# A change to a kernel

A Trainium2 kernel in raw Bass. Each change is traced through the code before it is run; then its result is given, and at the end why.

## The inputs

From the reference program:

~~~python
D_MODEL = 1024
BATCH = 1
SEQ = 256
DEPTH = 1
DEC_BATCH = 1
DEC_SEQ = 64
PAST_LEN = 256
CHUNK = 64
Q_BLOCK = 128
A_HEADS = 8
A_DH = 64
A_DV = 2 * A_DH
B_HEADS = 16
B_DH = 64
ROPE_THETA = 500000.0
ROPE_DIMS = A_DH // 4
N_GROUPS = 4
EXP_PER_GROUP = 8
N_EXPERTS = N_GROUPS * EXP_PER_GROUP
TOP_K = 2
D_EXPERT = 256
EPS = 1e-6
NEG_INF = -1e30
A_QW = 2 * A_HEADS * A_DH
A_KW = 2 * A_HEADS * A_DH
A_VW = A_HEADS * A_DV
B_W = B_HEADS * B_DH
IN_COLS = A_QW + A_KW + A_VW + 3 * B_W + 2 * D_MODEL
kernel_name = 'hybrid_diffattn_stickbreak_hmoe_stream_step'
_drawn_inputs = setup_inputs
def setup_inputs(seed: int = 0) -> dict:
    key = jax.random.key(seed)
    ks = jax.random.split(key, 32)
    f32 = jnp.float32
    def nrm(k, shape, scale):
        return jax.random.normal(k, shape, dtype=f32) * scale
    D = D_MODEL
    return {
        'x_prompt': nrm(ks[0], (BATCH, SEQ, D), 1.0),
        'x_sample': nrm(ks[1], (DEC_BATCH, DEC_SEQ, D), 1.0),
        'cache_a_k': nrm(ks[2], (DEPTH, DEC_BATCH, PAST_LEN, 2 * A_HEADS, A_DH), 1.0),
        'cache_a_v': nrm(ks[3], (DEPTH, DEC_BATCH, PAST_LEN, A_HEADS, A_DV), 1.0),
        'cache_b_k': nrm(ks[4], (DEPTH, DEC_BATCH, PAST_LEN, B_HEADS, B_DH), 1.0),
        'cache_b_v': nrm(ks[5], (DEPTH, DEC_BATCH, PAST_LEN, B_HEADS, B_DH), 1.0),
        'c_prompt': nrm(ks[6], (BATCH, D), 1.0),
        'c_sample': nrm(ks[7], (DEC_BATCH, D), 1.0),
        'norm1_g': 1.0 + nrm(ks[8], (DEPTH, D), 0.02),
        'norm2_g': 1.0 + nrm(ks[9], (DEPTH, D), 0.02),
        'w_ada': nrm(ks[10], (DEPTH, D, 6 * D), 0.5 * D ** -0.5),
        'b_ada': nrm(ks[11], (DEPTH, 6 * D), 0.02),
        'w_in': nrm(ks[12], (DEPTH, D, IN_COLS), D ** -0.5),
        'a_qnorm_g': 1.0 + nrm(ks[13], (DEPTH, A_DH), 0.02),
        'a_knorm_g': 1.0 + nrm(ks[14], (DEPTH, A_DH), 0.02),
        'a_lam_q1': nrm(ks[15], (DEPTH, A_DH), 0.1),
        'a_lam_k1': nrm(ks[16], (DEPTH, A_DH), 0.1),
        'a_lam_q2': nrm(ks[17], (DEPTH, A_DH), 0.1),
        'a_lam_k2': nrm(ks[18], (DEPTH, A_DH), 0.1),
        'a_subln_g': 1.0 + nrm(ks[19], (DEPTH, A_DV), 0.02),
        'w_oa': nrm(ks[20], (DEPTH, A_VW, D), A_VW ** -0.5),
        'w_ob': nrm(ks[21], (DEPTH, B_W, D), B_W ** -0.5),
        'w_out': nrm(ks[22], (DEPTH, D, D), D ** -0.5),
        'w_rg': nrm(ks[23], (DEPTH, D, N_GROUPS), D ** -0.5),
        'b_rg': nrm(ks[24], (DEPTH, N_GROUPS), 0.01),
        'w_re': nrm(ks[25], (DEPTH, D, N_EXPERTS), D ** -0.5),
        'b_re': nrm(ks[26], (DEPTH, N_EXPERTS), 0.01),
        'w1': nrm(ks[27], (DEPTH, N_EXPERTS, D, D_EXPERT), D ** -0.5),
        'w3': nrm(ks[28], (DEPTH, N_EXPERTS, D, D_EXPERT), D ** -0.5),
        'w2': nrm(ks[29], (DEPTH, N_EXPERTS, D_EXPERT, D), D_EXPERT ** -0.5),
    }
def setup_inputs(seed=0):
    import zlib
    import numpy as np
    out = dict(_drawn_inputs(seed))
    spreads = {}
    factors = {'cache_b_k': 7.11,
     'cache_b_v': 3.284,
     'norm1_g': 3.039,
     'norm2_g': 6.121,
     'a_qnorm_g': 8.0,
     'a_knorm_g': 2.926,
     'a_lam_q1': 7.977,
     'a_lam_k1': 8.0,
     'a_lam_q2': 8.0,
     'a_lam_k2': 8.0,
     'a_subln_g': 8.0,
     'b_rg': 8.0,
     'b_re': 8.0,
     'cache_a_k': 8.0,
     'cache_a_v': 8.0}
    for name, (base, spread) in spreads.items():
        noise = np.random.default_rng([zlib.crc32(name.encode()), seed]).standard_normal(out[name].shape)
        drawn = base * np.exp(spread * noise) if base else spread * noise
        out[name] = __import__('jax').numpy.asarray(drawn.astype(out[name].dtype))
    for name, factor in factors.items():
        out[name] = (out[name] * factor).astype(out[name].dtype)
    return out
~~~

## The kernel

This version passes the check below. Parts that the changes do not touch are left out, as marked.

~~~python
from contextlib import ExitStack
import numpy as np
import concourse.bass as bass
from concourse import mybir
P = 128
D = 1024
KD = D // P
SEQ, DEC, PAST = 256, 64, 256
TOK = SEQ + DEC
TILES = 3
PADDED = TILES * P
A_HEADS, B_PAIRS = 8, 8
GROUPS, PER_GROUP = 4, 8
EXPERTS = GROUPS * PER_GROUP
PAIRS = EXPERTS // 2
RING = 3
FE = 256
# ... lines 18 to 23 stand in the diff
ADA_COLS = 256
UNIT = 3 * P
MIX_COLS = 256
ALU = mybir.AluOpType
ACT = mybir.ActivationFunctionType
AX = mybir.AxisListType.X
# ... lines 30 to 33 left out
C_ID, C_TRI, C_LT, C_ROPEC, C_ROPES = 0, 128, 256, 384, 432
C_TOK, C_THR, C_W4, C_W8, C_E = 480, 483, 488, 492, 500
C_ALL = 532
def shape_constants():
# ... lines 38 to 48 left out
    c[:, C_ROPES:C_ROPES + 48] = np.concatenate([-sin, sin], 2).reshape(P, 48)
    c[:, C_TOK:C_TOK + 3] = pos
    c[:, C_THR:C_THR + MAX_ROUNDS] = np.arange(MAX_ROUNDS) * SLOTS
    c[:, C_W4:C_W4 + 4] = 4 - np.arange(4)
# ... lines 53 to 59 stand in the diff
    return P if t < 2 else DEC
def build(nc, t_in, t_out):
    g = t_in
    ctx = ExitStack()
    with ctx:
        def sem(name):
            return ctx.enter_context(nc.semaphore(name))
        top = nc.sbuf_base
        end = top + nc.sbuf_bytes_remaining
        def place(name, shape, dt, at):
            assert at + 4 * int(np.prod(shape[1:])) <= end, name
            return nc.alloc_sbuf_tensor_at(name, shape, dt, offset=at)
        cursor = [(top + 31) // 32 * 32]
        def take(name, shape, dt=F32):
            at = cursor[0]
            cursor[0] += (4 * int(np.prod(shape[1:])) + 31) // 32 * 32
            return place(name, shape, dt, at)
        cst = take("cst", [P, C_ALL])
        ident = cst[:, C_ID:C_ID + P]
        tri_neg = cst[:, C_TRI:C_TRI + P]
        before = cst[:, C_LT:C_LT + P]
# ... lines 81 to 84 left out
        lam_rows = take("lam_rows", [P, 4, 64])
        lam_prod = take("lam_prod", [P, 2, 64])
        lam_sum = take("lam_sum", [P, 2])
        lam_exp = take("lam_exp", [P, 2])
        neg_lam = take("neg_lam", [P, 1])
        gqk = take("gqk", [P, 4, 64])
        vec_rows = take("vec_rows", [80, P])
        vec_cols = take("vec_cols", [P, 80])
        c_cols = take("c_cols", [P, KD, 32])
        lam_end = cursor[0]
        subln = take("subln", [P, 1])
        c_sig = take("c_sig", [80, P])
        mod = take("mod", [P, 48, 2])
        gain1 = take("gain1", [P, KD, 2])
# ... lines 99 to 105 left out
        x_sb = take("x_sb", [P, TILES, D])
        xnT = take("xnT", [P, KD, PADDED])
        hT_hi = take("hT_hi", [P, KD, PADDED], F32R)
        hT_lo = take("hT_lo", [P, KD, PADDED], F32R)
        oT_hi = take("oT_hi", [P, KD, TOK], F32R)
        oT_lo = take("oT_lo", [P, KD, TOK], F32R)
        hT_at = cursor[0] - 4 * (2 * KD * PADDED + 2 * KD * TOK)
        raw_at = cursor[0]
        raw = [take(f"raw{j}", [P, KD, UNIT]) for j in range(2)]
        split_at = cursor[0]
        w_hi = [take(f"w_hi{j}", [P, KD, UNIT], F32R) for j in range(2)]
        w_lo = [take(f"w_lo{j}", [P, KD, UNIT], F32R) for j in range(2)]
        attn_at = cursor[0]
        stage = [take(f"stage{j}", [P, TILES, UNIT]) for j in range(2)]
# ... lines 120 to 135 left out
        a_rec = take("a_rec", [P, 2, 3])
        osq = take("osq", [P, TILES, P])
        o_ss = take("o_ss", [P, 3])
        o_ln = take("o_ln", [P, 3])
# ... lines 140 to 149 stand in the diff
        xn = place("xn", [P, TILES, D], F32, attn_at)
        cursor[0] = attn_at
        b_qT = [take(f"b_qT{j}", [P, TOK]) for j in range(2)]
        b_kT = [take(f"b_kT{j}", [P, 640]) for j in range(2)]
        b_vT = take("b_vT", [P, PADDED])
        b_v = [take(f"b_v{j}", [P, TILES, P]) for j in range(2)]
        b_ktok = [take(f"b_ktok{j}", [P, TILES, P]) for j in range(2)]
        b_kc = [take(f"b_kc{j}", [P, 2, P]) for j in range(2)]
# ... lines 158 to 162 left out
        sig = [place(f"sig{m}", [P, TOK], F32, attn_at + 4 * TOK * m) for m in range(2)]
        sig_r = [place(f"sig_r{m}", [P, TOK], F32, attn_at + 4 * TOK * (2 + m)) for m in range(2)]
        late = attn_at + 16 * TOK
        g1b = place("g1b", [P, 2, D], F32, late)
        wtmp = place("wtmp", [P, TILES, MIX_COLS], F32, late + 8192)
        ew = []
        cursor[0] = ew_at = (end - RING * 2 * 4 * (2 * KD * FE + 2 * D)) // 32 * 32
        for q in range(2 * RING):
            ew.append((take(f"e{q}_w1", [P, KD, FE]), take(f"e{q}_w3", [P, KD, FE]), take(f"e{q}_w2", [P, 2, D])))
        ya, yb = (place(n, [P, TILES, D], F32, ew_at + 2 * 4 * (2 * KD * FE + 2 * D) * (j + 1)) for j, n in enumerate(("ya", "yb")))
        cursor[0] = hT_at
        g2b = take("g2b", [P, 2, D])
        rows_at = cursor[0]
        xn2 = place("xn2", [P, TILES, D], F32, rows_at)
        h2tok = place("h2tok", [P, TILES, D], F32, rows_at)
        xg = [take(f"xg{q}", [P, D]) for q in range(RING)]
        y_at = cursor[0]
        y_sb = [take(f"y_sb{j}", [P, D]) for j in range(2)]
# ... lines 181 to 185 left out
        assert cursor[0] <= ew_at
        cursor[0] = hT_at - 4 * KD * PADDED
# ... lines 188 to 190 left out
        assert cursor[0] <= hT_at
# ... lines 192 to 194 left out
        assert cursor[0] <= lam_end
# ... lines 196 to 224 left out
        assert cursor[0] <= y_at + 8 * D
        ps = ctx.enter_context(nc.psum_tensor("ps", [P, 8, 512], F32))
        h2_dram = nc.dram_tensor("h2_rows", [PADDED, D], F32).ap()
        tab_dram = nc.dram_tensor("slot_table", [MAX_ROUNDS * SLOTS * EXPERTS, 3], F32).ap()
        y_dram = nc.dram_tensor("expert_rows", [1 + 2 * TOK, D], F32).ap()
        small_in = sem("small_in"); rows_in = sem("rows_in"); x_in = sem("x_in"); router_in = sem("router_in")
        setup_done = sem("setup_done"); zero_ready = sem("zero_ready")
        c_act = sem("c_act"); c_dve = sem("c_dve"); vecT_done = sem("vecT_done"); vec_ready = sem("vec_ready")
        raw_loaded = [sem(f"raw_loaded{j}") for j in range(2)]
        ada_in = [sem(f"ada_in{n}") for n in range(4)]; late_in = [sem(f"late_in{n}") for n in range(2)]
        ada_used = sem("ada_used"); late_used = sem("late_used")
        first_out = sem("first_out"); late_out = sem("late_out"); mod_T = sem("mod_T"); mod_ready = sem("mod_ready")
        lam_dve = sem("lam_dve"); lam_act = sem("lam_act")
        n_rstd = sem("n_rstd"); n_scaled = sem("n_scaled"); n_T = sem("n_T")
        n_out_a = sem("n_out_a"); n_out_v = sem("n_out_v")
        h_full = sem("h_full"); h_hi = sem("h_hi"); h_ready = sem("h_ready")
        split_hi = sem("split_hi"); split_done = sem("split_done");
        a_cache = [sem(f"a_cache{j}") for j in range(2)]
        a_proj = sem("a_proj"); a_staged = sem("a_staged")
        a_sq = sem("a_sq"); a_ss = sem("a_ss"); a_rs = sem("a_rs"); a_scaled = sem("a_scaled"); a_roped = sem("a_roped")
        a_stored = [sem(f"a_stored{j}") for j in range(2)]
        a_qkT = sem("a_qkT"); a_qkT_act = sem("a_qkT_act"); a_qkT_dve = sem("a_qkT_dve")
        a_s = [sem(f"a_s{f}") for f in range(2)]
# ... lines 248 to 280 left out
        w_ada3 = g["w_ada"].rearrange("(k p) n -> p k n", p=P)
        prj3 = [g[n].rearrange("(k p) n -> p k n", p=P) for n in ("w_oa", "w_ob", "w_out")]
        def f32(ap):
            return ap.bitcast(F32)
        def ring_count(r, p):
            return r * len(range(p % RING, PAIRS, RING)) + p // RING + 1
# ... lines 287 to 330 stand in the diff
                sp.dma_start(kc[:], ks.rearrange("(t p) n -> p t n", p=P)[:, :, bass.ds(h * P, P)]).then_inc(s, 16)
                sp.dma_start(vc[:], vs.rearrange("(t p) n -> p t n", p=P)[:, :, bass.ds(h * P, P)]).then_inc(s, 16)
            def store(src_k, src_v, outs, h, s):
                kp, vp, kss, vss = outs
                for dst, src in ((kp, src_k), (vp, src_v)):
                    sp.dma_start(dst.rearrange("(t p) n -> p t n", p=P)[:, :, bass.ds(h * P, P)], src[:, 0:2, :]).then_inc(s, 16)
                for dst, src in ((kss, src_k), (vss, src_v)):
                    sp.dma_start(dst[:, bass.ds(h * P, P)], src[0:DEC, 2, :]).then_inc(s, 16)
            def a_cache_load(h, j, first):
                if not first:
# ... lines 341 to 343 left out
            def a_weights(h, j):
                sp.wait_ge(split_done, S_A + h + 1)
                load_unit(0, h + 2, j)
            def a_store(h, j):
                sp.wait_ge(a_roped, h + 1)
# ... lines 349 to 354 stand in the diff
            a_weights(1, 1)
            a_store(0, 0)
            for n in range(2):
# ... lines 358 to 365 left out
            for j in range(2):
                sp.wait_ge(split_done, S_A + 7 + j)
                load_prj(j, prj3[0] if j else w_in3[:, :, 6 * D:7 * D], 0)
# ... lines 369 to 375 left out
            def mix_loads(gate_col, prj, s0, c):
                for j in range(2):
                    units = sp.to_reg(s0 + 2 * c - 1 + j)
                    sp.wait_ge(small_in, 16)
                    sp.wait_ge(split_done, units)
                    load_prj(j, prj if j else w_in3[:, :, gate_col:gate_col + D], c)
            with sp.Fori(1, 4) as c:
                mix_loads(6 * D, prj3[0], S_MIXA, c)
            for j in range(2):
                sp.wait_ge(split_done, S_B - 1 + j)
                load_unit(3 * D, j, j)
            def b_iteration(p, j, load, first):
                if load:
                    sp.wait_ge(split_done, S_B + p + 1)
                    load_unit(3 * D, p + 2, j)
                if first:
# ... lines 392 to 417 left out
            with sp.Fori(1, 4) as c:
                mix_loads(7 * D, prj3[1], S_MIXB, c)
# ... lines 420 to 422 left out
            def load_pair(r, p):
                q, after = p % RING, sp.to_reg(PAIRS * r + max(p, 2))
                sp.wait_ge(small_in, 16)
# ... lines 426 to 430 left out
                sp.wait_ge(small_in, 16)
# ... lines 432 to 439 left out
            count = sp.alloc_register("sp_rounds")
            sp.reg_mov(count, 1)
            with sp.Fori(0, count) as r:
# ... lines 443 to 445 left out
                sp.reg_load(count, rnd_i[0:1, 0:1])
            for t in range(2):
                sp.wait_ge(y_done, t + 1)
                sp.dma_start(t_out["y_prompt"][t * P:(t + 1) * P], x_sb[:, t, :]).then_inc(stored, 16)
            sp.wait_ge(y_sample_done, 1)
            sp.dma_start(t_out["y_sample"], x_sb[0:DEC, 2, :]).then_inc(stored, 16)
# ... lines 452 to 455 left out
        def _(pe):
            def bank(b):
                return ps[:, b, :]
            def mm3(out, lhs_hi, lhs_lo, rhs_hi, rhs_lo, first, last):
                nc.tensor.matmul(out, lhs_hi, rhs_hi, start=first, stop=False, skip_group_check=True)
                nc.tensor.matmul(out, lhs_hi, rhs_lo, start=False, stop=False, skip_group_check=True)
                return nc.tensor.matmul(out, lhs_lo, rhs_hi, start=False, stop=last, skip_group_check=True)
            def mm(out, lhs, rhs, first, last=True):
                return nc.tensor.matmul(out, lhs, rhs, start=first, stop=last, skip_group_check=True)
# ... lines 465 to 467 left out
            nc.tensor.transpose(ps[:, 0, 0:80], vec_rows[:], ident[0:80, 0:80]).then_inc(vecT_done, 1)
            pe.wait_ge(vec_ready, 1)
            def ada(buf, out, done):
                n = ADA_COLS // len(out)
                for k in range(KD):
                    for m in range(len(out)):
                        last = mm(out[m], c_cols[:, k, :], buf[:, k, m * n:(m + 1) * n], k == 0, k == KD - 1)
                last.then_inc(done, 1)
            def rows_to_columns(src, k, b):
# ... lines 477 to 503 stand in the diff
                ada(ada_late[n], [ps[32 * b:32 * b + 32, 7, 384:512] for b in (2 * n, 2 * n + 1)], late_used)
            def mix_part(c, s0, j, first):
                rhs_hi, rhs_lo, done, used = ((hT_hi, hT_lo, x_g, x_e), (oT_hi, oT_lo, x_o, x_mix))[j]
                pe.wait_ge(split_done, s0 + 2 * c + j + 1)
                if not first:
                    pe.wait_ge(used, (0 if s0 == S_MIXA else 8) + 2 * c)
                for m in range(2):
                    sl = slice(m * P, (m + 1) * P)
                    for k in range(KD):
                        last = mm3(ps[:, 2 * j + m, 0:TOK], w_hi[j][:, k, sl], w_lo[j][:, k, sl],
                                   rhs_hi[:, k, 0:TOK], rhs_lo[:, k, 0:TOK], k == 0, k == KD - 1)
                last.then_inc(done, 1)
            def gate(c, s0, first):
                mix_part(c, s0, 0, first)
            def mix(c, s0, first):
                if not first:
                    gate(c, s0, False)
                mix_part(c, s0, 1, first)
            def proj_tile(h, j, t, first):
                if t == 0:
                    pe.wait_ge(split_done, S_A + h + 1)
                if not first:
# ... lines 526 to 533 stand in the diff
            def a_iteration(h, j, P_on, qk_on, s1_on, o_on, cache_value):
                jq = 1 - j
                if P_on:
                    proj_tile(h, j, 0, isinstance(h, int) and h == 0)
                if o_on:
# ... lines 539 to 546 left out
                    for t, pairs in ((0, ((0, v[:, 0, :]),)), (1, ((1, v[:, 0, :]), (2, v[:, 1, :]))),
                                     (2, ((3, vc[:, 0, :]), (4, vc[:, 1, :]), (5, v[:, 2, :])))):
                        for n, (blk, rhs) in enumerate(pairs):
                            last = mm(ps[:, 7, t * P:(t + 1) * P], aT[:, blk * P:(blk + 1) * P], rhs,
                                      n == 0, n == len(pairs) - 1)
                    last.then_inc(a_pv, 1)
                if s1_on:
                    pe.wait_ge(a_exp[0], h - 1)
                    for mp in range(2):
                        r = slice(64 * mp, 64 * mp + 64)
                        last = mm(ps[:, 5 + mp, 0:320], qkT[r, 256:384], qkT[r, 640:960], True)
# ... lines 558 to 563 left out
                if o_on:
                    l = h - 3
                    pe.wait_ge(a_on, l + 1)
                    for t in range(TILES):
                        last = nc.tensor.transpose(ps[:, 4, t * P:(t + 1) * P], o_n[:, t, :], ident)
                    last.then_inc(a_oT, 1)
                    ada_chunk(h, 0)
                if qk_on:
# ... lines 572 to 575 left out
                    for n, src in enumerate((st[:, 0, 0:P], st[:, 1, 0:P], st[:, 2, 0:P], st[:, 0, P:2 * P])):
                        nc.tensor.transpose(ps[:, 3, n * P:(n + 1) * P], src, ident)
# ... lines 578 to 580 left out
                    for n, src in enumerate((st[:, 1, P:2 * P], a_kc[jq][:, 0, :], a_kc[jq][:, 1, :], st[:, 2, P:2 * P])):
                        last = nc.tensor.transpose(ps[:, 4, n * P:(n + 1) * P], src, ident)
# ... lines 583 to 739 left out
            for u in range(4):
                pe.wait_ge(split_done, S_OUT + u + 1)
                for t in range(TILES):
# ... lines 743 to 747 left out
                    for k in range(KD):
                        sl = slice(t * P, min((t + 1) * P, TOK))
# ... lines 750 to 784 left out
            def gather_T(r, p):
# ... lines 786 to 793 left out
                for k in range(4, KD):
                    last = nc.tensor.transpose(ps[:, 1, (k - 4) * P:(k - 3) * P], xg[p % RING][:, k:D:KD], ident)
# ... lines 796 to 798 left out
            def hidden(r, p):
# ... lines 800 to 806 left out
                for w in range(2):
                    for k in range(KD):
                        for half in range(2):
                            c = slice(SLOTS * half, SLOTS * (half + 1))
                            last = mm(ps[c, 2 + j, w * FE:(w + 1) * FE], xgT[j][:, k, c], ew[2 * q + half][w][:, k, :],
# ... lines 812 to 815 left out
            def hid_T(r, p):
# ... lines 817 to 821 left out
                for m in range(2):
                    last = nc.tensor.transpose(ps[:, 4, m * P:(m + 1) * P], hid[j][:, m:FE:2], ident)
# ... lines 824 to 826 left out
            def down(r, p):
# ... lines 828 to 834 left out
                for part in range(2):
                    for m in range(2):
                        for half in range(2):
                            c = slice(SLOTS * half, SLOTS * (half + 1))
                            last = mm(ps[c, 5 + part, :], hidT[j][:, m, c], ew[2 * q + half][2][:, m, part * 512:(part + 1) * 512],
# ... lines 840 to 849 left out
                    if p:
                        down(r, p - 1)
                    hid_T(r, p)
                down(r, PAIRS - 1)
# ... lines 854 to 859 stand in the diff
            def root(dst, tmp, src, n, done):
                A(tmp, src, ACT.Ln, bias=eps[:, 0:1], scale=1.0 / n)
                act.drain()
                A(dst, tmp, ACT.Exp, scale=-0.5).then_inc(done, 1)
            def norm_rows(scratch, added=None):
                for t in range(TILES):
                    if added is not None:
                        act.wait_ge(o_added, added + t)
                    A(scratch[:, t, :], x_sb[:, t, :], ACT.Square, accum_out=stat[:, t:t + 1])
                act.drain()
                root(rstd[:], stat_ln[:], stat[:], D, n_rstd)
            def norm_out():
# ... lines 872 to 903 stand in the diff
                    act.wait_ge(a_staged, 3 * h)
                    if not (isinstance(h, int) and h == 1):
                        act.wait_ge(a_ss, h - 1)
# ... lines 907 to 911 left out
                if loaded is not None:
                    split(jq, loaded, None if isinstance(h, int) and h == 0 else (a_proj, 3 * h),
                          MIX_COLS if isinstance(h, int) and h >= 7 else UNIT)
                def stage_out(t):
# ... lines 916 to 921 left out
                    A(stage[j][:, t, :], ps[:, t, 0:UNIT], ACT.Copy).then_inc(a_staged, 1)
                if P_on:
                    stage_out(0)
                if o_on:
                    act.wait_ge(a_pv, h - 2)
                    A(osq[:], ps[:, 7, 0:PADDED].rearrange("p (t c) -> p t c", t=TILES), ACT.Square).then_inc(a_osq, 1)
                    act.wait_ge(a_oss, h - 2)
                    root(o_rs[:], o_ln[:], o_ss[:], P, a_ors)
                if s1_on:
                    act.wait_ge(a_max[1], h - 1)
                    for mp in range(2):
                        last = A(probs[mp][:, 384:704], ps[:, 5 + mp, 0:320], ACT.Exp, bias=a_nmx[:, mp, 2:3],
# ... lines 934 to 937 left out
                if o_on:
                    act.wait_ge(a_oT, h - 2)
                    A(oT_hi[:, bass.ds(h - 3, 1), :].rearrange("p a n -> p (a n)"), ps[:, 4, 0:TOK], ACT.Copy,
                      scale=subln[:, 0:1]).then_inc(a_ohi, 1)
                if qk_on:
                    act.wait_ge(a_qkT, h)
                    A(qkT[:, 0:512], ps[:, 3, :], ACT.Copy).then_inc(a_qkT_act, 1)
                if o_on:
                    act.wait_ge(late_used, 2 * h - 4)
                    A(late_rows[:, bass.ds((h - 3) * P, P)], ps[:, 7, 384:512], ACT.Copy).then_inc(late_out, 1)
                if P_on:
                    stage_out(2)
                if s1_on:
                    act.wait_ge(a_aT, h - 1)
                    A(aT[:, 0:512], ps[:, 3, :], ACT.Copy).then_inc(a_aT_act, 1)
                if qk_on:
                    act.wait_ge(a_max[0], h)
                    for mp in range(2):
                        for t, sl in ((0, slice(0, 128)), (1, slice(128, 384))):
                            last = A(probs[mp][:, sl], ps[:, 5 + mp, sl], ACT.Exp, bias=a_nmx[:, mp, t:t + 1],
# ... lines 958 to 966 left out
            def mix(c, s0, n0, next_loaded, first):
                for m in range(2):
# ... lines 969 to 971 left out
                    A(sig[m][:], ps[:, m, 0:TOK], ACT.Exp, scale=-1.0).then_inc(x_e, 1)
# ... lines 973 to 981 left out
            def b_iteration(p, j, P_on, z_on, w_on, loaded):
# ... lines 983 to 988 left out
                if P_on:
                    act.wait_ge(b_q, p + 1)
                    A(b_qT[j][:], ps[:, 0, 0:TOK], ACT.Copy, scale=0.125).then_inc(b_q_out, 1)
                if w_on:
                    act.wait_ge(b_o, p - 1)
                    A(oT_hi[:, bass.ds(p - 2, 1), :].rearrange("p a n -> p (a n)"), ps[:, 3, 0:TOK], ACT.Copy).then_inc(b_ohi, 1)
# ... lines 995 to 1010 left out
                if P_on:
# ... lines 1012 to 1014 left out
                    A(b_kT[j][:, 0:TOK], ps[:, 1, 0:TOK], ACT.Copy).then_inc(b_k_out, 1)
# ... lines 1016 to 1028 left out
            for s in range(2):
                act.wait_ge(gb_done, s + 1)
                A(g1b[:, s, :], ps[:, 4 + 2 * s:6 + 2 * s, :], ACT.Copy).then_inc(gb_ready, 1)
            act.wait_ge(x_mix, 16)
            A(oT_hi[:], xnT[:, :, 0:TOK], ACT.Copy).then_inc(m_hi, 1)
            for s in range(2):
                act.wait_ge(gb_done, s + 3)
                A(g2b[:, s, :], ps[:, 4 + 2 * s:6 + 2 * s, :], ACT.Copy).then_inc(gb_ready, 1)
# ... lines 1037 to 1041 left out
            for k in range(0, KD, 2):
                act.wait_ge(n_T, KD + k + 1)
                for s, sl in PADDED_SEQUENCES:
                    last = A(xnT[:, k, sl], ps[:, k, sl], ACT.Identity, scale=gain2[:, k, s:s + 1],
                             bias=mod[:, 24 + k, s:s + 1])
# ... lines 1047 to 1049 left out
            for t in range(TILES):
                for half in range(2):
                    act.wait_ge(r_T, 2 * t + half + 1)
                    A(h2tok[:, t, half * 512:(half + 1) * 512], ps[:, 2 + 2 * t + half, :], ACT.Copy).then_inc(r_rows, 1)
# ... lines 1054 to 1059 left out
            def columns_out(r, p):
                act.wait_ge(e_Ta, PAIRS * r + p + 1)
                act.wait_ge(e_h, PAIRS * r + p + 1)
                A(xgT[p % 2][:, 0:4, :], ps[:, 0, :].rearrange("p (k s) -> p k s", k=4), ACT.Copy).then_inc(e_xTa, 1)
            def expo(r, p):
                act.wait_ge(e_h, PAIRS * r + p + 3)
                act.wait_ge(e_hid, PAIRS * r + p + 1)
                A(h_e[p % 2][:], ps[:, 2 + p % 2, 0:FE], ACT.Exp, scale=-1.0).then_inc(e_exp, 1)
            def hid_out(r, p):
                act.wait_ge(e_hT, PAIRS * r + p + 3)
                act.wait_ge(e_y, PAIRS * r + p + 1)
                A(hidT[p % 2][:], ps[:, 4, 0:2 * P].rearrange("p (m s) -> p m s", m=2), ACT.Copy).then_inc(e_hTc, 1)
            def rows_out(r, p):
                act.wait_ge(e_y, PAIRS * r + p + 3)
                act.wait_ge(y_stored[p % 2], 16 * (8 * r + p // 2 + 1))
                A(y_sb[p % 2][:, 0:512], ps[:, 5, :], ACT.Copy, scale=row_w[:, p:p + 1]).then_inc(e_ya, 1)
# ... lines 1076 to 1087 left out
        def _(dve):
            V = nc.vector
            dve.wait_ge(c_act, 1)
            V.tensor_scalar(c_sig[64:80, :], c_sig[64:80, :], 1.0, None, ALU.add)
# ... lines 1092 to 1094 left out
            V.tensor_tensor(vec_rows[64:80, :], vec_rows[64:80, :], c_sig[64:80, :], ALU.mult).then_inc(c_dve, 1)
            dve.wait_ge(vecT_done, 1)
            V.tensor_copy(vec_cols[:], ps[:, 0, 0:80])
            V.memset(c_cols[:], 0.0)
# ... lines 1099 to 1111 stand in the diff
                    V.tensor_scalar(dst[:, t, :], x_sb[:, t, :], rstd[:, t:t + 1], None, ALU.mult).then_inc(n_scaled, 1)
            def norm_out():
                for k in range(1, KD, 2):
                    dve.wait_ge(n_T, k + 1)
                    V.tensor_copy(xnT[:, k, :], ps[:, 0 if k == KD - 1 else k, 0:PADDED]).then_inc(n_out_v, 1)
            def modulate(dst, src, k, gain, shift, sequences=SEQUENCES):
                for s, sl in sequences:
                    last = V.tensor_scalar(dst[:, k, sl], src[:, sl], gain[:, k, s:s + 1],
                                           mod[:, shift + k, s:s + 1], ALU.mult, ALU.add)
                return last
            def mod_columns(lo, parts, gain, scale_at, norm_at):
                for src in parts:
                    n = int(np.prod(src.shape[1:-1]))
# ... lines 1125 to 1131 stand in the diff
                V.scalar_tensor_tensor(gain[:], mod[:, scale_at:scale_at + KD, :], 1.0,
                                       vec_cols[:, norm_at:norm_at + KD].unsqueeze(2).broadcast_to([P, KD, 2]),
# ... lines 1134 to 1160 stand in the diff
                V.tensor_scalar(a_rec[:, 1, parts[0][0]:parts[-1][0] + 1], a_rec[:, 1, parts[0][0]:parts[-1][0] + 1],
                                neg_lam[:, 0:1], None, ALU.mult)
                for t, sl in parts:
                    V.tensor_scalar(amap[:, sl], probs[0][:, sl], a_rec[:, 0, t:t + 1], None, ALU.mult)
                dve.drain()
                for t, sl in parts:
                    last = V.scalar_tensor_tensor(amap[:, sl], probs[1][:, sl], a_rec[:, 1, t:t + 1], amap[:, sl],
                                                  ALU.mult, ALU.add)
                last.then_inc(a_comb, 1)
            def a_iteration(h, j, qk_on, s1_on, o_on, split_on):
                jq = 1 - j
                if qk_on:
                    dve.wait_ge(a_sq, h)
                    V.tensor_reduce(ss[:].rearrange("p (t n) -> p t n", t=TILES),
                                    sq[:].rearrange("p t (n c) -> p t n c", n=4), AX, ALU.add).then_inc(a_ss, 1)
                    dve.wait_ge(a_rs, h)
                    st = stage[jq][:, :, 0:256].rearrange("p t (n c) -> p t n c", n=4)
                    V.tensor_tensor(st, st, rs[:].rearrange("p (t n) -> p t n", t=TILES).unsqueeze(3).broadcast_to([P, TILES, 4, 64]),
                                    ALU.mult).then_inc(a_scaled, 1)
                if o_on:
                    dve.wait_ge(a_osq, h - 2)
                    V.tensor_reduce(o_ss[:], osq[:], AX, ALU.add).then_inc(a_oss, 1)
# ... lines 1183 to 1185 left out
                    V.tensor_tensor(o_n[:], ps[:, 7, 0:PADDED].rearrange("p (t c) -> p t c", t=TILES),
                                    o_rs[:].unsqueeze(2).broadcast_to([P, TILES, P]), ALU.mult).then_inc(a_on, 1)
                if s1_on:
                    dve.wait_ge(a_s[1], h - 1)
                    V.tensor_reduce(a_mx[:, :, 2:3], ps[:, 5:7, 0:320], AX, ALU.max)
                    dve.drain()
                    V.tensor_scalar(a_nmx[:, :, 2:3], a_mx[:, :, 2:3], -1.0, None, ALU.mult).then_inc(a_max[1], 1)
                    dve.wait_ge(a_exp[1], h - 1)
                    combine([(2, slice(384, 704))], 1)
                if o_on:
                    dve.wait_ge(a_ohi, h - 2)
                    dst = lambda x: x[:, bass.ds(h - 3, 1), :].rearrange("p a n -> p (a n)")
                    V.scalar_tensor_tensor(dst(oT_lo), ps[:, 4, 0:TOK], subln[:, 0:1], f32(dst(oT_hi)),
                                           ALU.mult, ALU.subtract).then_inc(a_olo, 1)
# ... lines 1200 to 1202 left out
                if split_on:
                    split(h + 1, jq, MIX_COLS if isinstance(h, int) and h >= 7 else UNIT)
# ... lines 1205 to 1207 left out
                if qk_on:
# ... lines 1209 to 1211 left out
                    V.tensor_reduce(a_mx[:, :, 0:1], ps[:, 5:7, 0:128], AX, ALU.max)
                    V.tensor_reduce(a_mx[:, :, 1:2], ps[:, 5:7, 128:384], AX, ALU.max)
                    dve.drain()
                    V.tensor_scalar(a_nmx[:, :, 0:2], a_mx[:, :, 0:2], -1.0, None, ALU.mult).then_inc(a_max[0], 1)
                    dve.wait_ge(a_exp[0], h)
                    combine([(0, slice(0, 128)), (1, slice(128, 384))], 0)
# ... lines 1218 to 1225 left out
            def mix(c, s0, n0, split_next):
# ... lines 1227 to 1236 left out
                for m in range(2):
                    dst = xnT[:, bass.ds(2 * c + m, 1), 0:TOK].rearrange("p a n -> p (a n)")
                    if n0:
                        V.tensor_tensor(sig_r[m][:], sig_r[m][:], ps[:, 2 + m, 0:TOK], ALU.mult)
                        dve.drain()
                        V.tensor_tensor(dst, dst, sig_r[m][:], ALU.add).then_inc(x_mix, 1)
                    else:
                        V.tensor_tensor(dst, sig_r[m][:], ps[:, 2 + m, 0:TOK], ALU.mult).then_inc(x_mix, 1)
# ... lines 1245 to 1253 left out
            def b_iteration(p, j, P_on, z_on, w_on, split_on, stored):
                jz = 1 - j
                if w_on:
                    dve.wait_ge(b_ohi, p - 1)
                    dst = lambda x: x[:, bass.ds(p - 2, 1), :].rearrange("p a n -> p (a n)")
                    V.tensor_tensor(dst(oT_lo), ps[:, 3, 0:TOK], f32(dst(oT_hi)), ALU.subtract).then_inc(b_olo, 1)
                if split_on:
                    split(S_B + p + 1, jz, MIX_COLS if isinstance(p, int) and p >= 7 else UNIT)
                if z_on:
# ... lines 1263 to 1266 left out
                    V.scalar_tensor_tensor(z_sp[1][:], ps[:, 6:8, 0:192], 0.0, z_na[1][:], ALU.max, ALU.add).then_inc(b_sp, 1)
# ... lines 1268 to 1270 left out
                    V.tensor_copy(b_ktok[jz][:], ps[:, 2, 0:PADDED].rearrange("p (t c) -> p t c", t=TILES)).then_inc(b_tk_out, 1)
# ... lines 1272 to 1274 left out
                    V.tensor_copy(b_v[jz][:], ps[:, 3, 0:PADDED].rearrange("p (t c) -> p t c", t=TILES)).then_inc(b_v_out, 1)
# ... lines 1276 to 1293 left out
            V.tensor_tensor(oT_lo[:], xnT[:, :, 0:TOK], f32(oT_hi[:]), ALU.subtract).then_inc(m_ready, 1)
            for u in range(4):
                for t in range(TILES):
# ... lines 1297 to 1299 left out
                    sl = slice(u * MIX_COLS, (u + 1) * MIX_COLS)
                    V.tensor_tensor(wtmp[0:r, t, :], ps[0:r, t + 3 * (u % 2), 0:MIX_COLS], g1b[0:r, t // 2, sl], ALU.mult)
                    dve.drain()
                    V.tensor_tensor(x_sb[0:r, t, sl], x_sb[0:r, t, sl], wtmp[0:r, t, :], ALU.add).then_inc(o_added, 1)
# ... lines 1304 to 1307 left out
            for k in range(1, KD, 2):
                dve.wait_ge(n_T, KD + k + 1)
                modulate(xnT, ps[:, 0 if k == KD - 1 else k, :], k, gain2, 24, PADDED_SEQUENCES).then_inc(n_out_v, 1)
# ... lines 1311 to 1326 left out
            V.tensor_tensor(lsub[:], lg[:, :, 0:4], bc(gmax[:], 4), ALU.subtract).then_inc(r_sub, 1)
# ... lines 1328 to 1345 left out
            V.tensor_tensor(e2[:], m2[:], m1[:], ALU.subtract).then_inc(r_e2, 1)
            for n, eh in enumerate((eh1, eh2)):
                dst = E1[n][:].rearrange("p t (g e) -> p t g e", g=GROUPS)
# ... lines 1349 to 1351 left out
            V.memset(M[DEC:P, 2, :], 0.0).then_inc(r_M, 1)
# ... lines 1353 to 1390 left out
            def swiglu(r, p):
# ... lines 1392 to 1400 left out
                V.tensor_tensor(hid[j][:], h_s[j][:], ps[:, 2 + j, FE:2 * FE], ALU.mult).then_inc(e_hid, 1)
            def rows_out(r, p):
                dve.wait_ge(e_y, PAIRS * r + p + 3)
                dve.wait_ge(y_stored[p % 2], 16 * (8 * r + p // 2 + 1))
                V.tensor_scalar(y_sb[p % 2][:, 512:1024], ps[:, 6, :], row_w[:, p:p + 1], None, ALU.mult).then_inc(e_yv, 1)
# ... lines 1406 to 1423 left out
            for t in range(2):
# ... lines 1425 to 1429 left out
                V.tensor_tensor(x_sb[:, t, :], x_sb[:, t, :], ya[:, t, :], ALU.add).then_inc(y_done, 1)
        @block.gpsimd
        def _(pool):
# ... lines 1433 to 1443 left out
            def rope(m, j, v_free):
# ... lines 1445 to 1458 left out
                G.tensor_tensor(x16, rope_x[:], rope_y[:], ALU.add).then_inc(a_roped, 1)
# ... lines 1460 to 1512 left out
            def gather(r, p):
# ... lines 1514 to 1518 left out
                G.indirect_dma_start(xg[p % RING][:], None, h2_dram,
                                     bass.IndirectOffsetOnAxis(ap=idx[:, p:p + 1], axis=0),
                                     bounds_check=PADDED - 1, oob_is_err=False).then_inc(gathered[p % RING], 16)
# ... lines 1522 to 1552 left out
            for t in (0, 2, 1):
                for n, dst in enumerate((ya, yb)):
                    first, r = 1 + n * TOK + t * P, rows_of(t)
                    pool.dma_start(dst[0:r, t, :], y_dram[first:first + r]).then_inc(back[t], 16)
# ... lines 1557 to 1561 left out
            G.tensor_tensor(x_sb[0:DEC, 2, :], x_sb[0:DEC, 2, :], ya[0:DEC, 2, :], ALU.add).then_inc(y_sample_done, 1)
# ... lines 1563 to 1586 left out
~~~

## The check

Each version is built for the chip and then run in the instruction-level simulator with its race detector on. The run must end, and the outputs must be finite and agree with the reference within bounds. A version can fail by a data race, a semaphore race, a deadlock, NaN or inf, wrong values, a read of memory that it has not written, or a refusal by the build. The simulator fills memory that was never written with NaN and refuses most reads of bytes that still belong to an earlier tile.

## Change 1, to the kernel above

~~~diff
--- before.py
+++ after.py
@@ -18,6 +18,7 @@
 SLOTS = 64
 MAX_ROUNDS = TOK // SLOTS
 EPS = 1e-6
+ADA_GROUP = (0, 0, 0, 1, 1, 1, 2, 3)
 NEG = -1e30
 NO_ROW = 1 << 16
 LAM_INIT = 0.2
@@ -53,7 +54,6 @@
     c[:, C_W8:C_W8 + 8] = 8 - np.arange(8)
     c[:, C_E:C_E + 32] = np.arange(32)
     return c
-DVE_K = 5
 SEQUENCES = ((0, slice(0, SEQ)), (1, slice(SEQ, TOK)))
 PADDED_SEQUENCES = ((0, slice(0, SEQ)), (1, slice(SEQ, PADDED)))
 def rows_of(t):
@@ -140,10 +140,10 @@
         o_rs = take("o_rs", [P, 3])
         o_n = take("o_n", [P, TILES, P])
         a_end = cursor[0]
-        ada_buf = [place(f"ada_buf{n}", [P, KD, ADA_COLS], F32, hT_at + 4 * KD * ADA_COLS * n) for n in range(4)]
-        assert hT_at + 16 * KD * ADA_COLS <= raw_at
-        first_rows = place("first_rows", [P, 2, ADA_COLS], F32, hT_at + 16 * KD * ADA_COLS)
-        assert hT_at + 16 * KD * ADA_COLS + 8 * ADA_COLS <= raw_at
+        ada_at = [hT_at + 8 * D * k for k in range(5)] + [(end - 24 * D) // 32 * 32 + 8 * D * k for k in range(3)]
+        ada_first = [place(f"ada_first{k}", [P, 2 * D], F32, ada_at[k]) for k in range(KD)]
+        first_rows = place("first_rows", [P, D // 2], F32, ada_at[4] + 8 * D)
+        assert ada_at[4] + 8 * D + 2 * D <= raw_at
         late_rows = place("late_rows", [P, D], F32, hT_at - 4 * KD * PADDED)
         ada_late = [take(f"ada_late{n}", [P, KD, ADA_COLS]) for n in range(2)]
         cursor[0] = a_end
@@ -287,44 +287,30 @@
         block = ctx.enter_context(nc.Block())
         @block.sync
         def _(sp):
-            sp.dma_start(cst[:], g["shape_constants"]).then_inc(small_in, 16)
             sp.dma_start(vec_rows[64:72, :], g["c_prompt"].rearrange("a (k p) -> (a k) p", p=P)).then_inc(small_in, 16)
             sp.dma_start(vec_rows[72:80, :], g["c_sample"].rearrange("a (k p) -> (a k) p", p=P)).then_inc(small_in, 16)
-            sp.dma_start(vec_rows[0:48, :], g["b_ada"].rearrange("(k p) -> k p", p=P)).then_inc(small_in, 16)
-            sp.dma_start(vec_rows[48:56, :], g["norm1_g"].rearrange("(k p) -> k p", p=P)).then_inc(small_in, 16)
-            sp.dma_start(vec_rows[56:64, :], g["norm2_g"].rearrange("(k p) -> k p", p=P)).then_inc(small_in, 16)
             def load_unit(base, h, j):
                 for n in range(3):
                     sp.dma_start(raw[j][:, :, n * P:(n + 1) * P],
                                  w_in3[:, :, bass.ds(base + n * D + h * P, P)]).then_inc(raw_loaded[j], 16)
-            def load_ada(c):
-                sp.dma_start(ada_buf[c % 4][:], w_ada3[:, :, c * ADA_COLS:(c + 1) * ADA_COLS]).then_inc(ada_in[c % 4], 16)
+            def load_first(k):
+                sp.dma_start(ada_first[k][:], w_ada3[:, k, 0:2 * D]).then_inc(ada_in[ADA_GROUP[k]], 16)
             def load_late(h, n):
                 if not (isinstance(h, int) and h == 0):
                     sp.wait_ge(late_used, 2 * h + n - 1)
                 sp.dma_start(ada_late[n][:], w_ada3[:, :, bass.ds((8 + 2 * h + n) * ADA_COLS, ADA_COLS)]).then_inc(late_in[n], 16)
-            load_ada(0)
-            load_ada(1)
-            sp.dma_start(x_sb[:, 0:2, :], g["x_prompt"][0].rearrange("(t p) d -> p t d", p=P)).then_inc(x_in, 16)
-            sp.dma_start(x_sb[0:DEC, 2, :], g["x_sample"][0]).then_inc(x_in, 16)
-            for n, name in enumerate(("a_lam_q1", "a_lam_k1", "a_lam_q2", "a_lam_k2")):
-                sp.dma_start(lam_rows[:, n, :], g[name].partition_broadcast(P)).then_inc(rows_in, 16)
-            for n in range(4):
-                sp.dma_start(gqk[:, n, :], g["a_qnorm_g" if n < 2 else "a_knorm_g"].partition_broadcast(P)).then_inc(rows_in, 16)
-            sp.dma_start(subln[:], g["a_subln_g"].rearrange("(p a) -> p a", a=1)).then_inc(rows_in, 16)
+            for k in range(6):
+                load_first(k)
+            load_unit(0, 0, 0)
+            for k in range(6, KD):
+                load_first(k)
+            load_unit(0, 1, 1)
             sp.dma_start(rw[:, :, 0:4], g["w_rg"].rearrange("(k p) n -> p k n", p=P)).then_inc(router_in, 16)
             sp.dma_start(rw[:, :, 4:36], g["w_re"].rearrange("(k p) n -> p k n", p=P)).then_inc(router_in, 16)
             sp.dma_start(rb[:, 0:4], g["b_rg"].rearrange("(a n) -> a n", a=1)).then_inc(router_in, 16)
             sp.dma_start(rb[:, 4:36], g["b_re"].rearrange("(a n) -> a n", a=1)).then_inc(router_in, 16)
             sp.wait_ge(zero_ready, 1)
             sp.dma_start(tab_dram.rearrange("(p n) a -> p (n a)", p=P), zero[:]).then_inc(tab_zero, 16)
-            load_ada(2)
-            load_ada(3)
-            load_unit(0, 0, 0)
-            for c in range(4, 8):
-                sp.wait_ge(ada_used, c - 3)
-                load_ada(c)
-            load_unit(0, 1, 1)
             def load_prj(j, src, c):
                 sp.dma_start(raw[j][:, :, 0:MIX_COLS], src[:, :, bass.ds(c * MIX_COLS, MIX_COLS)]).then_inc(raw_loaded[j], 48)
             def cache(kc, vc, ks, vs, h, s):
@@ -349,6 +335,7 @@
                 store(stage[j][:, :, P:2 * P], stage[j][:, :, 2 * P:3 * P],
                       [t_out[n] for n in ("a_k_prompt", "a_v_prompt", "a_k_sample", "a_v_sample")], h, a_stored[j])
             sp.wait_ge(n_T, KD)
+            sp.wait_ge(ada_used, KD)
             a_cache_load(0, 0, True)
             a_cache_load(1, 1, True)
             a_weights(0, 0)
@@ -477,27 +464,24 @@
                 for t in range(TILES):
                     last = nc.tensor.transpose(ps[:, b, t * P:(t + 1) * P], src[:, t, k * P:(k + 1) * P], ident)
                 return last
-            def first_chunks(i):
-                for two in range(2):
-                    for j in (2 * two, 2 * two + 1):
-                        pe.wait_ge(ada_in[j], 16 * (i + 1))
-                    for k in range(KD):
-                        for j in (2 * two, 2 * two + 1):
-                            last = mm(ps[32 * j:32 * j + 32, 7, i * ADA_COLS:(i + 1) * ADA_COLS], c_cols[:, k, :],
-                                      ada_buf[j][:, k, :], k == 0, k == KD - 1)
-                    last.then_inc(ada_used, 2)
-            first_chunks(0)
+            def first_columns(ks):
+                for k in ks:
+                    pe.wait_ge(ada_in[ADA_GROUP[k]], 16 * ADA_GROUP.count(ADA_GROUP[k]))
+                    for j in range(4):
+                        last = mm(ps[32 * j:32 * j + 32, 7, :], c_cols[:, k, :], ada_first[k][:, j * 512:(j + 1) * 512],
+                                  k == 0, k == KD - 1)
+                    last.then_inc(ada_used, 1)
+            first_columns(range(3))
             pe.wait_ge(n_scaled, 3)
             for k in range(KD - 1):
                 rows_to_columns(xn, k, k).then_inc(n_T, 1)
             pe.wait_ge(n_out_a, 1)
             rows_to_columns(xn, KD - 1, 0).then_inc(n_T, 1)
+            first_columns(range(3, KD))
             pe.wait_ge(first_out, 1)
-            first_chunks(1)
-            pe.wait_ge(first_out, 2)
             pe.wait_ge(n_out_v, 3)
-            for n in range(4):
-                last = nc.tensor.transpose(ps[:, 5, n * P:(n + 1) * P], first_rows[:, n // 2, (n % 2) * P:(n % 2 + 1) * P], ident)
+            for m in range(4):
+                last = nc.tensor.transpose(ps[:, 5, m * P:(m + 1) * P], first_rows[:, m * P:(m + 1) * P], ident)
             last.then_inc(mod_T, 1)
             def ada_chunk(h, n):
                 pe.wait_ge(late_in[n], 16 * (h - 2))
@@ -526,8 +510,8 @@
                     pe.wait_ge(a_staged, 3 * h - 2 + t)
                 for k in range(KD):
                     sl = slice(t * P, (t + 1) * P)
-                    if first and t == 0 and k % 2 == 0:
-                        pe.wait_ge(h_ready, k // 2 + 1)
+                    if first and t == 0:
+                        pe.wait_ge(h_ready, k + 1)
                     last = mm3(ps[:, t, 0:UNIT], hT_hi[:, k, sl], hT_lo[:, k, sl], w_hi[j][:, k, :], w_lo[j][:, k, :],
                                k == 0, k == KD - 1)
                 last.then_inc(a_proj, 1)
@@ -854,6 +838,12 @@
         @block.scalar
         def _(act):
             A = nc.scalar.activation
+            act.dma_start(cst[:], g["shape_constants"]).then_inc(small_in, 16)
+            act.dma_start(vec_rows[0:48, :], g["b_ada"].rearrange("(k p) -> k p", p=P)).then_inc(small_in, 16)
+            act.dma_start(vec_rows[48:56, :], g["norm1_g"].rearrange("(k p) -> k p", p=P)).then_inc(small_in, 16)
+            act.dma_start(vec_rows[56:64, :], g["norm2_g"].rearrange("(k p) -> k p", p=P)).then_inc(small_in, 16)
+            act.dma_start(x_sb[:, 0:2, :], g["x_prompt"][0].rearrange("(t p) d -> p t d", p=P)).then_inc(x_in, 16)
+            act.dma_start(x_sb[0:DEC, 2, :], g["x_sample"][0]).then_inc(x_in, 16)
             nc.scalar.preload_act_table_set("natural_log_exp_and_others")
             act.wait_ge(small_in, 96)
             A(c_sig[64:80, :], vec_rows[64:80, :], ACT.Exp, scale=-1.0).then_inc(c_act, 1)
@@ -872,32 +862,31 @@
                 for k in range(0, KD, 2):
                     act.wait_ge(n_T, k + 1)
                     A(xnT[:, k, :], ps[:, k, 0:PADDED], ACT.Copy).then_inc(n_out_a, 1)
+            for n, name in enumerate(("a_lam_q1", "a_lam_k1", "a_lam_q2", "a_lam_k2")):
+                act.dma_start(lam_rows[:, n, :], g[name].partition_broadcast(P)).then_inc(rows_in, 16)
+            for n in range(4):
+                act.dma_start(gqk[:, n, :], g["a_qnorm_g" if n < 2 else "a_knorm_g"].partition_broadcast(P)).then_inc(rows_in, 16)
+            act.dma_start(subln[:], g["a_subln_g"].rearrange("(p a) -> p a", a=1)).then_inc(rows_in, 16)
             act.wait_ge(setup_done, 1)
             act.wait_ge(x_in, 32)
             norm_rows(xn)
+            norm_out()
             act.wait_ge(lam_dve, 1)
             A(lam_exp[:], lam_sum[:], ACT.Exp).then_inc(lam_act, 1)
-            def modulation_rows(i):
-                act.wait_ge(ada_used, 4 * (i + 1))
-                A(first_rows[:, i, :], ps[:, 7, i * ADA_COLS:(i + 1) * ADA_COLS], ACT.Copy).then_inc(first_out, 1)
-            modulation_rows(0)
-            norm_out()
             def split(j, loaded, used, width=UNIT):
                 act.wait_ge(raw_loaded[j], loaded)
                 if used is not None:
                     act.wait_ge(*used)
                 A(w_hi[j][:, :, 0:width], raw[j][:, :, 0:width], ACT.Copy).then_inc(split_hi, 1)
             split(0, 48, None)
-            modulation_rows(1)
+            act.wait_ge(ada_used, KD)
+            A(first_rows[:], ps[:, 7, :], ACT.Copy).then_inc(first_out, 1)
             act.wait_ge(mod_ready, 1)
             act.wait_ge(n_out_v, 4)
-            for k in range(DVE_K, KD):
-                for s, sl in SEQUENCES:
-                    A(xnT[:, k, sl], xnT[:, k, sl], ACT.Identity, scale=gain1[:, k, s:s + 1], bias=mod[:, k, s:s + 1])
-            act.drain()
-            for k in range(0, KD, 2):
-                act.wait_ge(h_full, min(k + 2, DVE_K))
-                A(hT_hi[:, k:k + 2, :], xnT[:, k:k + 2, :], ACT.Copy).then_inc(h_hi, 1)
+            for k in range(KD):
+                for s, sl in PADDED_SEQUENCES:
+                    last = A(hT_hi[:, k, sl], xnT[:, k, sl], ACT.Identity, scale=gain1[:, k, s:s + 1], bias=mod[:, k, s:s + 1])
+                last.then_inc(h_hi, 1)
             def a_iteration(h, j, P_on, qk_on, s1_on, o_on, loaded, store_value):
                 jq = 1 - j
                 if qk_on:
@@ -1099,13 +1088,6 @@
             dve.drain()
             V.tensor_copy(c_cols[:, :, 0:2], vec_cols[:, 64:80].rearrange("p (s k) -> p k s", s=2)).then_inc(vec_ready, 1)
             dve.drain()
-            dve.wait_ge(rows_in, 144)
-            for n in range(2):
-                V.tensor_tensor(lam_prod[:, n, :], lam_rows[:, 2 * n, :], lam_rows[:, 2 * n + 1, :], ALU.mult)
-            V.tensor_scalar(gqk[:, 0:2, :], gqk[:, 0:2, :], 0.125, None, ALU.mult)
-            V.tensor_scalar(subln[:], subln[:], 1.0 - LAM_INIT, None, ALU.mult)
-            dve.drain()
-            V.tensor_reduce(lam_sum[:], lam_prod[:], AX, ALU.add).then_inc(lam_dve, 1)
             def scale_rows(dst, n0):
                 dve.wait_ge(n_rstd, n0)
                 for t in range(TILES):
@@ -1125,7 +1107,7 @@
                     dst = mod[:, lo:lo + n, :]
                     bias = vec_cols[:, lo:lo + n].unsqueeze(2).broadcast_to([P, n, 2])
                     if len(src.shape) == 4:
-                        dst, bias = (x.rearrange("p (j m) s -> p j m s", m=2) for x in (dst, bias))
+                        dst, bias = (x.rearrange("p (j m) s -> p j m s", m=4) for x in (dst, bias))
                     V.tensor_tensor(dst, src, bias, ALU.add)
                     lo += n
                 dve.drain()
@@ -1134,27 +1116,33 @@
                                        ALU.add, ALU.mult).then_inc(mod_ready, 1)
                 dve.drain()
             scale_rows(xn, 1)
+            norm_out()
+            dve.wait_ge(rows_in, 144)
+            for n in range(2):
+                V.tensor_tensor(lam_prod[:, n, :], lam_rows[:, 2 * n, :], lam_rows[:, 2 * n + 1, :], ALU.mult)
+            V.tensor_scalar(gqk[:, 0:2, :], gqk[:, 0:2, :], 0.125, None, ALU.mult)
+            V.tensor_scalar(subln[:], subln[:], 1.0 - LAM_INIT, None, ALU.mult)
+            dve.drain()
+            V.tensor_reduce(lam_sum[:], lam_prod[:], AX, ALU.add).then_inc(lam_dve, 1)
             dve.wait_ge(lam_act, 1)
             V.tensor_tensor(neg_lam[:], lam_exp[:, 1:2], lam_exp[:, 0:1], ALU.subtract)
             dve.drain()
             V.tensor_scalar(neg_lam[:], neg_lam[:], -LAM_INIT, None, ALU.add)
-            norm_out()
             def split(s, j, width=UNIT):
                 dve.wait_ge(split_hi, s + 1)
                 V.tensor_tensor(w_lo[j][:, :, 0:width], raw[j][:, :, 0:width], f32(w_hi[j][:, :, 0:width]),
                                 ALU.subtract).then_inc(split_done, 1)
             split(0, 0)
             dve.wait_ge(mod_T, 1)
-            mod_columns(0, [ps[:, 5, i * 256:(i + 1) * 256].rearrange("p (m j s) -> p j m s", m=2, j=4)[:, :, :, 0:2] for i in range(2)],
+            mod_columns(0, [ps[:, 5, :].rearrange("p (m j s) -> p j m s", m=4, j=4)[:, :, :, 0:2]],
                         gain1, 8, 48)
             dve.wait_ge(n_out_a, 4)
             dve.wait_ge(n_out_v, 4)
-            for k in range(DVE_K):
-                modulate(xnT, xnT[:, k, :], k, gain1, 0).then_inc(h_full, 1)
-            for n in range(4):
-                ks = slice(2 * n, 2 * n + 2)
-                dve.wait_ge(h_hi, n + 1)
-                V.tensor_tensor(hT_lo[:, ks, :], xnT[:, ks, :], f32(hT_hi[:, ks, :]), ALU.subtract).then_inc(h_ready, 1)
+            for k in range(KD):
+                modulate(xnT, xnT[:, k, :], k, gain1, 0, PADDED_SEQUENCES)
+                dve.drain()
+                dve.wait_ge(h_hi, k + 1)
+                V.tensor_tensor(hT_lo[:, k, :], xnT[:, k, :], f32(hT_hi[:, k, :]), ALU.subtract).then_inc(h_ready, 1)
             def combine(parts, f):
                 V.reciprocal(a_rec[:, :, parts[0][0]:parts[-1][0] + 1], a_sum[:, :, parts[0][0]:parts[-1][0] + 1])
                 dve.drain()
~~~

### Trace

1. Hunks in order.
 - Constants: `ADA_GROUP` is added and `DVE_K` removed.
 - Space: `ada_buf` becomes eight `ada_first[k]` of [128, 2048] fp32, five at `hT_at` and three in the last 24 KiB; `first_rows` becomes [128, 512].
 - SP: six setup loads, `x_sb`, and the lambda, gqk and subln loads leave; `load_first` uses `ada_in[0..3]`; a wait `ada_used >= KD` is added.
 - PE: `first_chunks` becomes `first_columns` in bank 7; bank 5 transposes read the new `first_rows`; `proj_tile` waits `h_ready` per k.
 - ACT: six DMAs at the top, nine later; `norm_out` comes earlier; one `first_rows` copy; `hT_hi` is now made directly from `xnT` with gain and bias.
 - DVE: the lambda work moves after `norm_out`; `mod_columns` uses m=4; a new per-k loop does modulate, drain, wait `h_hi`, subtract into `hT_lo`.

2. Space. `hT_at` heads 2·12288 + 2·10240 = 45056 bytes. `ada_first[0..4]` take 40960, and `first_rows` takes 2048 after them, ending at 43008, so its assert holds. The other three lie at `end - 24576`. The lines that fix the whole attention layout are left out. The first user known to come early, `xn`, takes 12288 bytes at `attn_at`. Sizes printed up to `attn_at` come to roughly 152 KiB against a start near 184 KiB for the tail buffers, so `xn` is clear of them. Attention buffers such as `stage` are written on ACT only after its wait `ada_used >= KD`; the SP cache loads and late loads also come after the new SP wait. No conflict appears in printed lines.

3. Does the regrouped `ada_in` admit an early start? Group 0 has k=0,1,2 and the wait is 16·3 = 48; group 1 has k=3,4,5 and also 48; k=6 and k=7 have one each, 16. Every wait asks for the full count of the semaphore, and the Trainium skill's DMA page says only the full count means that all data landed. Closed.

4. Bank 7 accumulation. For k=0, j=0..3, `ps[32 * j:32 * j + 32, 7, :]` starts with `start=True`; each j is a separate quadrant. The PSUM page gives the zero region as bank by written quadrants, so no j clears another. k=1..7 accumulate, also across the transposes, which write banks 0 to 6 and bank 0 again. Operands are [128,32] and [128,512], both SBUF fp32, one bank wide. Legal.

5. Waits of the moved loads. `small_in` gets two DMAs from SP and four from ACT: 96, which matches `act.wait_ge(small_in, 96)`. `x_in` gets 32. `rows_in` gets 4+4+1 = 9, so 144 matches the DVE wait. Later SP waits on `small_in` 16 follow `n_T >= KD`, which already lies behind all six `small_in` loads.

6. Could the new order lock up? PE does `first_columns(range(3))`, then waits `n_scaled >= 3`. ACT gives `n_rstd` in `norm_rows`, DVE scales, PE transposes seven, ACT and DVE evacuate in `norm_out`, and PE takes k=7 into bank 0 after `n_out_a >= 1`. DVE then does lambda and gives `lam_dve`; ACT gives `lam_act`; ACT makes `w_hi[0]`; DVE splits. PE finishes k=3..7, so `ada_used` reaches 8; ACT copies to `first_rows` and gives `first_out`; PE transposes into bank 5 after `n_out_v >= 3` (k=5 is DVE's third). `mod_T`, then `mod_ready`. No cycle.

7. The modulation index. Column n·128 of quadrant j is chunk 4j+m. The source is `"p (m j s) -> p j m s"` with m=4, j=4, and s=32 cut to 2; dst is `"p (j m) s"` with m=4. Both give [128,4,4,2] and chunk 4j+m. Right for the first call; calls for the late columns are left out.

8. The new hi/lo loop. ACT, after `mod_ready >= 1` and `n_out_v >= 4`, runs for k=0..7:
 `A(hT_hi[:, k, sl], xnT[:, k, sl], ACT.Identity, scale=gain1..., bias=mod...)` then `h_hi`.
 DVE, after its own `mod_ready` increment and `n_out_a >= 4`, `n_out_v >= 4`, runs:
 `modulate(xnT, xnT[:, k, :], k, gain1, 0, PADDED_SEQUENCES)`, drain, `dve.wait_ge(h_hi, k + 1)`, subtract.
 `modulate` writes `dst[:, k, sl]` with dst = `xnT`, so DVE overwrites the slice that ACT reads as its unmodulated input.

9. Is ACT's read at k=0 ordered before DVE's write at k=0? The signal of the read is `h_hi`=1, and DVE waits for it only after the modulate and the drain. `n_out_a >= 4` comes from ACT's earlier `norm_out`, not from this read. In the other direction, ACT waits only on `mod_ready` and `n_out_v`, which precede the modulate. Neither order is imposed. Both engines are released by much the same event, the finish of `mod_columns`.

10. Middle trip, k=3: DVE reaches modulate 3 after `h_hi >= 3` (k=2 done) and its subtract for k=2. ACT meanwhile starts its k=3 reads without any wait. The write of `xnT[:, 3]` and the read of `xnT[:, 3]` are again unordered. Last trip, k=7, has the same shape: DVE has seen `h_hi >= 7` and ACT's read of k=7 would only be shown by 8. `dve.drain()` orders DVE with itself alone. If the write came first, ACT would apply gain and bias twice, so the conflict also harms the values. The old code had no such conflict: for k<5 ACT's copy waited `h_full`, and for the rest ACT itself did the modulation before `h_hi`.

11. Overwrite of `ada_first` by `hT_hi` and `hT_lo`: ACT's writes follow its `ada_used >= KD`; DVE's `hT_lo` writes follow `mod_T`, which PE gives after `first_out`, hence after all eight. Clean. PE's `h_ready >= k + 1` matches eight increments, each after both hi and lo of that k. Banks 0 to 2 are free by then through `n_out_a` and `n_out_v`.

12. Padding: columns 320 to 383 now receive gain and bias; they were already fed to the projection and stay finite if the pad rows of `x_sb` do, whose filling lies in left-out lines.

13. Weighing: sizes, counts and wait chains close, and nothing earlier in the run fails on printed lines. The in-place DVE modulate of `xnT[:, k, :]` against ACT's read of the same bytes is unordered on every schedule, from k=0 on. The detector is expected to report this data race; wrong values would be only its consequence on some timings.

Verdict before the run: it fails with a data race (chance of passing: 3 in 100).

### Result

The version failed with a data race.

~~~text
RaceCondition: Single-core race (core 0)
WRITE(xnT_74) without proper synchronization with prior op READ(xnT_74) which is Activation instruction #29, but this WRITE is only synchronized with Activation instructions through #28.
Prior Instruction I-4586 : ACT Activation wait:S[n_out_v]>=4 out=[dt.float32r@hT_hi_75_set:[[3072, 128], [1, 256]]] in=[dt.float32@xnT_74_set:[[3072, 128], [1, 256]], dt.float32@mod_64_set:[[96, 128], [1, 1]], dt.float32@gain1_65_set:[[16, 128], [1, 1]], 0] func=ActivationFunctionType.Identity 
Current Instruction I-5584 : DVE TensorScalarPtr wait:S[n_out_v]>=4 out=[dt.float32@xnT_74_set:[[3072, 128], [1, 256]]] in=[dt.float32@xnT_74_set:[[3072, 128], [1, 256]], dt.float32@gain1_65_set:[[16, 128], [1, 1]], dt.float32@mod_64_set:[[96, 128], [1, 1]]] op0=AluOpType.mult reverse0=False op1=AluOpType.add reverse1=False apply_transpose=False is_tensor_scalar_addr=False is_scalar_tensor_tensor=False is_tensor_tensor_scan=False negate_second_output=False 
Prior Instruction Traceback:
  File
~~~

## Trying a fix

Step 9 found this: READ(xnT_74), Activation #29 (I-4586), is ACT's first `hT_hi` pass at k=0; the WRITE, I-5584, is DVE's first in-place `modulate`, covered only through #28. The repair must put `h_hi >= k + 1` ahead of each write; moving the existing wait does so.

~~~diff
--- before.py
+++ after.py
@@ -1140,7 +1140,7 @@
             dve.wait_ge(n_out_v, 4)
             for k in range(KD):
+                dve.wait_ge(h_hi, k + 1)
                 modulate(xnT, xnT[:, k, :], k, gain1, 0, PADDED_SEQUENCES)
                 dve.drain()
-                dve.wait_ge(h_hi, k + 1)
                 V.tensor_tensor(hT_lo[:, k, :], xnT[:, k, :], f32(hT_hi[:, k, :]), ALU.subtract).then_inc(h_ready, 1)
             def combine(parts, f):
~~~

ACT raises `h_hi` on the last of its two reads of slice k, so both halves are read before DVE writes them, for every k. ACT's loop waits for nothing from DVE's loop, so no cycle arises, and all counts stay at eight. The drain still separates the modulate from the subtract. What remains is a fault that this race hid, likely in the left-out attention layout, the late `mod_columns` calls or the padding. A pass is more likely than not. Chance of passing: 84 in 100.

The patched version passed the check.

The pass shows that the race is gone and that no printed or left-out line hid a second fault from this check; the patched version was not run on a chip. The patch cures the fault and gives up the overlap of DVE's modulate with ACT's pass over the same slice. "The repair must put `h_hi >= k + 1` ahead of each write" is false: a separate destination for the modulate would also do.

## Why change 1 failed

The rule comes from the message and the code: a write over bytes whose old values another engine reads must be ordered after that read, and a wait placed after the write comes too late. Before the change, ACT's copies waited on `h_full` for the slices that DVE modulated, and ACT modulated the others itself.

A chip would be exposed too: the Trainium skill's architecture page, "The Big Picture", says that engines run in parallel and that unsynchronised access to the same memory is a real hazard.

The trace in hindsight. Step 9 decided it, and steps 8 and 10 hold with it.

Step 2 is false where it says "Sizes printed up to `attn_at` come to roughly 152 KiB": `x_sb` 12288, `xnT` 12288, `hT` 24576, `oT` 20480, `raw` 24576 and `w_hi`/`w_lo` 49152 bytes make 143360, 140 KiB, and the printed small buffers from `cst` to `gain1` add 7648, so the printed sizes come to about 147.5 KiB. Its conclusion that `xn` is clear of the tail buffers does not depend on the difference.

Step 1 is false where it says that six setup loads leave SP beside `x_sb`: four leave (`cst`, `b_ada`, `norm1_g`, `norm2_g`), and the `c_prompt` and `c_sample` loads stay, as step 5 counts them. In step 7, "Column n·128" should read m·128.

Steps 2, 7 and 12 rested partly on left-out lines. The patched version's pass settles, for the simulator, the doubts on space, the late `mod_columns` calls and the padded columns, since those lines stay.

To carry over. When a change lets two engines compute from the same buffer and one of them writes its result in place, check that every read of the same bytes by the other is ordered against that write: a read of the old values must be complete before the write, and a read of the new values must come after it. A wait that stands between the write and the writer's next use of the other's result orders neither.
